# A change to a kernel

A Trainium2 kernel in raw Bass. Each change is traced through the code before it is run; then its result is given, and at the end why.

## The inputs

From the reference program:

~~~python
D_MODEL = 1024
BATCH = 1
SEQ = 512
DEPTH = 2
HEAD_DIM = 64
H_A = D_MODEL // HEAD_DIM
KV_A = 4
G_A = H_A // KV_A
WINDOW_A = 128
BLOCK_A = 128
H_B = D_MODEL // HEAD_DIM
DILATED_GROUPS = ((128, 1), (512, 4), (2048, 16))
N_GROUPS_B = len(DILATED_GROUPS)
BLOCK_B = 64
D_FF = -(-8 * D_MODEL // (3 * 256)) * 256
RMS_EPS = 1e-6
NEG = -1e30
DEPTH_2 = 1
CTX_LEN = 256
GRID_W = 64
H_M = 8
D_HM = 64
W_M = H_M * D_HM
H_R = 8
D_HR = 64
W_R = H_R * D_HR
MIX_W = W_M + W_R
W_LORA = 64
A_LORA = 64
G_LORA = 128
CONV_K = 3
CONV_CH = 2 * W_M + 3 * W_R
SECTION_WIDTHS = (W_M, W_M, W_R, W_R, W_R, W_M, W_M, 4 * H_M, W_LORA, W_LORA, A_LORA, G_LORA)
IN_COLS = sum(SECTION_WIDTHS)
SPLIT_POINTS = tuple(int(v) for v in np.cumsum(SECTION_WIDTHS)[:-1])
CHUNK = 64
N_GROUPS = 4
E_PER_GROUP = 8
N_EXPERTS = N_GROUPS * E_PER_GROUP
TOP_K_IN_GROUP = 2
D_EXPERT = 512
MOE_BLOCK = 256
ALPHA = (2.0 * DEPTH_2) ** 0.25
BETA = (8.0 * DEPTH_2) ** -0.25
DECAY_SCALE = math.exp(-0.5)
def setup_inputs(seed=0):
    out = dict(first_inputs(seed))
    for name, value in second_inputs(seed + 1).items():
        if name != "x":
            out[name + "_2"] = value
    return out
def setup_inputs(seed=0):
    import zlib
    import numpy as np
    out = dict(_drawn_inputs(seed))
    spreads = {}
    factors = {'norm_mix': 3.337,
     'sink_a': 21.344,
     'ctx_2': 3.955,
     'c_ctx_2': 3.542,
     'm_bias_i_2': 14.157,
     'm_bias_f_2': 2.698,
     'm_norm_w_2': 4.641,
     'r_kk_2': 138.409,
     'r_ka_2': 3.158,
     'r_norm_w_2': 4.119,
     'r_norm_b_2': 19.394,
     'ln2_b_2': 2.823,
     'rt_g_b_2': 19.681,
     'rt_e_b_2': 14.563}
    for name, (base, spread) in spreads.items():
        noise = np.random.default_rng([zlib.crc32(name.encode()), seed]).standard_normal(out[name].shape)
        drawn = base * np.exp(spread * noise) if base else spread * noise
        out[name] = jnp.asarray(drawn.astype(out[name].dtype))
    for name, factor in factors.items():
        out[name] = (out[name] * factor).astype(out[name].dtype)
    return out
~~~

## The kernel

This version passes the check below. Parts that the changes do not touch are left out, as marked.

~~~python
from contextlib import ExitStack
import numpy as np
import concourse.bass as bass
from concourse import mybir
F32 = mybir.dt.float32
F32R = mybir.dt.float32r
U32 = mybir.dt.uint32
FLAG = mybir.dt.bfloat16
ALU = mybir.AluOpType
ACT = mybir.ActivationFunctionType
AX = mybir.AxisListType
P = 128
# ... lines 13 to 71 left out
    def feed(self, sp, units, ahead=RING, first=0, rounds=0, between=None):
# ... lines 73 to 103 left out
class Core:
    def __init__(self, nc):
        self.nc, self.retired = nc, []
    def semaphores(self, name, names):
        fresh = [self.nc.alloc_semaphore(f"{name}_{n}") for n in names]
        if self.retired:
            self.nc.clear_and_free_semaphores(self.retired)
        self.retired = fresh
        return fresh
class Normed:
# ... lines 114 to 119 left out
    def use(self, semaphores):
        n = len(self.NAMES)
        (self.h_hi_ready, self.h_lo_ready, self.summed, self.mean_ready, self.root_ready, self.rstd_ready, self.turned,
         self.columns_ready) = semaphores[:n]
        if self.fresh:
            self.sq = Squares(self.c, self.x, self.squares, semaphores[n:n + 2])
        return semaphores[len(self.names()):]
# ... lines 127 to 173 left out
class Squares:
    NAMES = ("squared", "added_up")
    def __init__(self, c, x, tmp, semaphores):
        self.c, self.x, self.tmp = c, x, tmp
        self.squared, self.added = semaphores
# ... lines 179 to 190 left out
def ffn_stage(nc, c, w, h, x, gain, name, next_gain=None, ahead=1, rows=()):
    with ExitStack() as ctx:
# ... lines 193 to 198 left out
        squares, added_up, gated, up_ready, z_added, sums_done, *rest = c.semaphores(
# ... lines 200 to 205 left out
        with nc.Block() as block:
            @block.sync
            def _(sp):
                if rows:
                    rows_stored = nc.alloc_semaphore("rows_stored")
                    def store_rows():
                        for to, of in rows:
                            sp.dma_start(to, of, allow_slow_non_contiguous=True).then_inc(rows_stored, 16)
# ... lines 214 to 315 left out
class ContextNorm:
# ... lines 317 to 319 left out
        self.c, self.src, self.parts, self.rows, self.scale, self.shift, self.kept = c, src, parts, rows, scale, shift, kept
        self.squares = parts[1][:, :, :].bitcast(F32)
    def use(self, semaphores):
        (self.summed, self.mean_ready, self.centered, self.squared, self.square_summed, self.var_ready, self.root_ready, self.rstd_ready,
         self.scaled, self.placed, self.hi_ready, self.lo_ready, self.stored) = semaphores
# ... lines 325 to 374 left out
def out_stage(nc, c, w, o, parts, x, name, kept=None, context=None):
    BANKS = 7 if context else 8
    with ExitStack() as ctx:
        chunk_done, added, o_hi_ready, o_ready, x_back, squared, added_up, *more = c.semaphores(
# ... lines 379 to 462 left out
def project_a_stage(nc, c, w, h, x, x_of, ident, gain, q, k_, v, scale, constants):
    KVC = 2
    bank = c.bank
    with ExitStack() as ctx:
        normed = Normed(ctx, nc, c, x, h, gain, "proj_a", columns=1, fresh=True)
        fresh = c.semaphores("proj_a", normed.names() + ("chunk_done", "copied", "v_done", "v_copied", "scale_loaded",
                                                        "constants_loaded"))
        chunk_done, copied, v_done, v_copied, scale_loaded, constants_loaded = normed.use(fresh)
        with nc.Block() as block:
            @block.sync
            def _(sp):
# ... lines 474 to 480 left out
                for to, of in constants:
                    sp.dma_start(to, of).then_inc(constants_loaded, 16)
# ... lines 483 to 554 left out
class Modulation:
# ... lines 556 to 562 left out
        self.spread, self.pick, self.rows = sb("spread", [P, DC, ADA_WIDE]), sb("pick", [P, ADA_WIDE]), sb("rows", [P, self.n_out * P])
    def use(self, semaphores):
        self.cleared, self.spread_ready, self.pick_ready, self.rows_turned, self.strips_added, self.mod_ready, self.mod1_ready = semaphores
# ... lines 566 to 583 left out
        rows = self.rows[:, :].rearrange("p (m q i) -> p q m i", q=ADA_TILES, i=ADA_WIDE)
# ... lines 585 to 603 left out
def attention_stage(nc, c, w, items, name, sink, project=None, modulation=None):
# ... lines 605 to 610 left out
    with ExitStack() as ctx:
# ... lines 612 to 616 left out
        (scores_done, biased, negtop_ready, sink_shifted, prob_ready, sunk_ready, total_ready, rden_ready, prob_scaled,
         turned, probT_ready, out_done, out_copied, pair_chunk_done, pair_chunk_copied, *more) = c.semaphores(name, (
# ... lines 619 to 643 left out
        def chunks_after(i):
            if not project or i >= N:
                return []
            pair, j = i // in_pair + 1, i % in_pair
# ... lines 648 to 837 left out
        rows = [slice(half * DH, (half + 1) * DH) for half in range(2)]
# ... lines 839 to 851 left out
        rows = [slice(half * DH, (half + 1) * DH) for half in range(2)]
# ... lines 853 to 864 left out
class ProjectB:
# ... lines 866 to 870 left out
    def copy(self, eng, w, pair, j, done, copied):
# ... lines 872 to 880 left out
        if j % 2 == 0:
            eng.scalar_tensor_tensor(out=dst, in0=src, scalar=self.scale[:, pair:pair + 1], in1=rstd, op0=ALU.mult, op1=ALU.mult).then_inc(copied, 1)
        else:
            eng.tensor_tensor(dst, src, rstd, ALU.mult).then_inc(copied, 1)
def values_b_stage(nc, c, w, h, x, gain, v, dist, constants):
    with ExitStack() as ctx:
        normed = Normed(ctx, nc, c, x, h, gain, "v_b", columns=2)
        whole_dist = ctx.enter_context(nc.sbuf_tensor("whole_dist", [P, TT, T + 2 * P], F32))
        copied_act, copied_dve, dist_loaded, dist_ready, constants_loaded = normed.use(c.semaphores(
# ... lines 890 to 892 left out
        with nc.Block() as block:
            @block.sync
            def _(sp):
                sp.dma_start(whole_dist[:, :, :], dist[1]).then_inc(dist_loaded, 16)
                for to, of in constants:
                    sp.dma_start(to, of).then_inc(constants_loaded, 16)
# ... lines 899 to 956 left out
MC = DM // P
NH = 8
CTX = 256
TA = CTX + T
# ... lines 961 to 972 left out
E_GROUPS, E_EACH = 4, 8
# ... lines 974 to 978 left out
class Entry:
# ... lines 980 to 986 left out
    def use(self, semaphores):
        (self.zeroed, self.mean_ready, self.floor_ready, self.power_ready, self.power_root_ready, self.x_scale_ready, self.centered, self.squared,
         self.square_summed, self.var_ready, self.var_root_ready, self.scale_ready, self.scaled, self.placed, self.h_hi_ready, self.h_lo_ready,
         self.x_ready, self.loaded, self.stored) = semaphores
    def load(self, sp):
        for to, of in self.loads:
            sp.dma_start(to, of).then_inc(self.loaded, 16)
# ... lines 994 to 1057 left out
SIDE = (0, 32)
GR = 40
# ... lines 1060 to 1070 left out
class Gates:
# ... lines 1072 to 1077 left out
        g.bm, g.rows = self.b, (self.low, self.reset, self.m)
    def use(self, semaphores):
        (self.dve_step, self.neg_ready, self.exp_ready, self.ln_ready, self.pre_ready, self.post_ready, self.turned, self.cleared) = semaphores
# ... lines 1081 to 1089 left out
    def of(self, x):
# ... lines 1091 to 1101 left out
    def scan_forward(self, dve):
        side = slice(0, 32)
        self.step(dve.tensor_tensor_scan(self.m[side, :], self.low[side, :], self.u.li[side, :], 0.0, ALU.add, ALU.max), False)
        self.step(dve.tensor_tensor_scan(self.b[side, :], self.reset[side, :], self.low[side, :], 0.0, ALU.mult, ALU.add), False)
    def scan_backward(self, dve):
        side = slice(32, GR)
# ... lines 1108 to 1112 left out
    def edges(self, dve):
# ... lines 1114 to 1117 left out
        for d in range(2):
            side = slice(SIDE[d], SIDE[d] + NH)
# ... lines 1120 to 1127 left out
    def finish(self, dve):
        g, small = self.g, self.small
        def tiles(x):
            return x[0:GR, :].rearrange("p (j t) -> p j t", t=P)
        self.step(dve.tensor_tensor(tiles(g.inter), tiles(self.b), small[:, 0, :].unsqueeze(2).broadcast_to([GR, TAT, P]), ALU.add), False)
        self.step(dve.tensor_tensor(tiles(self.reset), tiles(self.low), small[:, 1, :].unsqueeze(2).broadcast_to([GR, TAT, P]), ALU.add))
        dve.tensor_scalar(self.of(self.m), self.of(self.m), -1.0, None, ALU.mult).then_inc(self.pre_ready, 1)
    def logarithm(self, act):
        b = self.b[0:GR, :]
        act.wait_ge(self.neg_ready, 1)
        act.activation(b, b, ACT.Exp).then_inc(self.exp_ready, 1)
        act.wait_ge(self.exp_ready, 1)
# ... lines 1140 to 1151 left out
def project_in_stage(nc, c, w, h, u, pads, entry, gates, constants):
    items = [("mixed", 0), ("lw", 0), ("lg", 0)] + [("mo", m) for m in range(MC)] + [("conv", m) for m in range(CONV_CHUNKS)]
    CONV_FIRST = len(items) - CONV_CHUNKS
    chunk_done, copied, convolved, v_copied_act, v_copied_dve, silu_done, ones_written, constants_loaded, blank, *rest = c.semaphores(
# ... lines 1156 to 1174 left out
    with nc.Block() as block:
        @block.sync
        def _(sp):
# ... lines 1178 to 1182 left out
            for to, of in constants:
                sp.dma_start(to, of).then_inc(constants_loaded, 16)
# ... lines 1185 to 1224 left out
        def _(act):
# ... lines 1226 to 1233 left out
            for n, (kind, m) in enumerate(items):
# ... lines 1235 to 1258 left out
                elif kind == "mixed":
# ... lines 1260 to 1262 left out
                    for dst, at in ((u.li, 0), (u.lf, 64)):
                        for side in SIDE:
                            to, of = slice(side, side + NH), slice(at + side, at + side + NH)
# ... lines 1266 to 1330 left out
def gates_stage(nc, c, u, g, constants):
    cols_copied, spread, spread_copied, constants_loaded = c.semaphores("gates", ("cols_copied", "spread", "spread_copied", "constants_loaded"))
    with nc.Block() as block:
        @block.sync
        def _(sp):
            for to, of in constants:
                sp.dma_start(to, of).then_inc(constants_loaded, 16)
            sp.wait_ge(constants_loaded, 16 * len(constants))
        @block.tensor
        def _(pe):
            for d in range(2):
                for mm in range(MC):
# ... lines 1343 to 1347 left out
                    pe.matmul(c.wide[n % 2][:, T:T + TAT], u.pair[:, n, :], g.inter[:, end:TA:P],
# ... lines 1349 to 1360 left out
def mlstm_stage(nc, c, u, g, hsum):
    with ExitStack() as ctx:
# ... lines 1363 to 1371 left out
        (k_turned, k_copied, kw_ready, gain_done, state_step, bm_spread, masked, exp_ready, qk_done, sc_ready, out_done,
         den_step, h_ready, h_added, sq_ready, square_summed, safe_ready) = c.semaphores("ml", (
             "k_turned", "k_copied", "kw_ready", "gain_done", "state_step", "bm_spread", "masked", "exp_ready", "qk_done",
# ... lines 1375 to 1380 left out
        shown = list(first_of)
        assert shown[0] == MC
        BM, QK, OUT, GAIN = c.bank[0:2], c.bank[2:4], c.bank[4:6], c.bank[6:8]
        with nc.Block() as block:
            @block.tensor
            def _(pe):
# ... lines 1387 to 1412 left out
                scores(shown[0])
                for n, (d, p, t) in enumerate(steps):
                    if n < shown[0]:
# ... lines 1416 to 1419 left out
                    if t >= 2:
                        for q in range(2):
                            pe.wait_ge(sc_ready, first_of[n] + q + 1)
                        if n != shown[-1]:
                            scores(shown[shown.index(n) + 1])
                        i, lt = first_of[n], (t - 2) * P
                        pe.wait_ge(state_step, 2 * n)
                        if n == shown[0]:
# ... lines 1428 to 1450 left out
            def _(act):
# ... lines 1452 to 1459 left out
                for i, (n, d, t, q) in enumerate(groups):
                    act.wait_ge(masked, 4 * (i + 1))
                    act.activation(expo[:, i % 2, :, :], expo[:, i % 2, :, :], ACT.Exp).then_inc(exp_ready, 1)
# ... lines 1463 to 1465 left out
            def _(dve):
# ... lines 1467 to 1481 left out
                def weigh(n):
                    for q in range(2):
                        i = first_of[n] + q
                        dve.wait_ge(exp_ready, i + 1)
# ... lines 1486 to 1492 left out
                for n, (d, p, t) in enumerate(steps):
                    following = shown[shown.index(n) + 1] if n in shown[:-1] else None
# ... lines 1495 to 1502 left out
                    if n == 0:
                        mask(shown[0])
                    if n == shown[0] - 1:
                        weigh(shown[0])
# ... lines 1507 to 1539 left out
LEVELS = 7
def rwkv_prepare_stage(nc, c, u, r, f, rates_of, mask_loads, ident, begun):
    N = 2 * MC
    RB = 2
    with ExitStack() as ctx:
# ... lines 1545 to 1548 left out
        lw = u.lw, nc.alloc_sbuf_tensor_at("rp_lw1", [P, TA], F32, offset=c.x_at + 4 * (RB * (TA + TAT * (P + 1)) + 4))
        up = nc.alloc_sbuf_tensor_at("rp_up", [P, RB, TA], F32, offset=c.x_at)
        down = nc.alloc_sbuf_tensor_at("rp_down", [P, RB, TAT, P + 1], F32, offset=c.x_at + 4 * RB * TA)
        out = nc.alloc_sbuf_tensor_at("rp_out", [P, RB, TAT, 4, P], F32, offset=c.ring_at)
        small_at = c.ring_at + 4 * (RB * TAT * 4 * P + 3 * DM)
        edges = nc.alloc_sbuf_tensor_at("rp_edges", [P, 2, 2, MC, TAT], F32, offset=small_at)
        one_ka = nc.alloc_sbuf_tensor_at("rp_one_ka", [P, MC], F32, offset=small_at + 4 * 4 * MC * TAT)
        early = nc.alloc_sbuf_tensor_at("rp_early", [P, RB * TAT * 4 * P], F32, offset=c.ring_at)
        rk = r.bonus
        grown = early[:, 2 * TA + 2 * T:2 * TA + 2 * T + MC * TA].rearrange("p (m t) -> p m t", t=TA)
        heads = early[:, 2 * TA + 2 * T + MC * TA:2 * TA + 2 * T + MC * TA + MC * P].rearrange("p (m q) -> p m q", q=P)
        lowrank = r.lowrank
        (z_done, sg_ready, kap_ready, a_done, a_ready, grown_ready, rn_ready, heads_ready,
         spread, kh_ready, kmod_ready, rk_ready, minus_ready, bonus_done, bonus_ready, g_done, g_ready, turned, v_copied, rates_loaded, summed,
         edges_ready, exp_ready, m_done, masks_loaded, one_ka_ready, gain_step, edge_ready, gain_ready, lw_ready) = c.semaphores("rp", (
             "z_done", "sg_ready", "kap_ready", "a_done", "a_ready", "grown_ready",
             "rn_ready", "heads_ready", "spread", "kh_ready", "kmod_ready", "rk_ready", "minus_ready", "bonus_done", "bonus_ready", "g_done",
             "g_ready", "turned", "v_copied", "rates_loaded", "summed", "edges_ready", "exp_ready", "m_done",
             "masks_loaded", "one_ka_ready", "gain_step", "edge_ready", "gain_ready", "lw_ready"))
        col = lambda name, m: c.cols[:, COLS[name] + m:COLS[name] + m + 1]
        rr, kk, rv = (u.conv[:, n * MC:(n + 1) * MC, :] for n in (2, 3, 4))
        order = [(m, d) for m in range(MC) for d in range(2)]
        weights1, since = rates[:, 0:DM], rates[:, DM:].rearrange("p (d t) -> p d t", d=2)
        own, other = (slice(1, P + 1), slice(0, P)), (slice(0, P), slice(1, P + 1))
        def tiles(x):
            return x.rearrange("p (j t) -> p j t", t=P)
        def halves(x):
            return x.rearrange("p (h j) t -> p h j t", h=2)
        def sums(i):
            return c.wide[i % 2][:, :].rearrange("p (h x) -> p h x", h=2)[:, :, 0:3 * (P + 2)].rearrange("p h (j t) -> p h j t", t=P + 2)
        with nc.Block() as block:
            @block.sync
            def _(sp):
                sp.dma_start(rates[:, :], rates_of).then_inc(rates_loaded, 16)
                for to, of in mask_loads:
                    sp.dma_start(to, of).then_inc(masks_loaded, 16)
                for i, (m, d) in enumerate(order):
                    sp.wait_ge(m_done, i + 1)
                    first = ORDER[d][0]
                    if i == 1:
                        sp.wait_ge(g_done, MC)
                    sp.dma_start(f.first[d][:, m, :, :], out[:, d, first, :, :]).then_inc(f.first_here[d], 16)
                    if first > 0:
                        sp.dma_start(f.scratch[d, 0:first, :, m].rearrange("t p a x -> p t a x"), out[:, d, 0:first, :, :]).then_inc(f.stored[d], 16)
                    sp.dma_start(f.scratch[d, first + 1:TAT, :, m].rearrange("t p a x -> p t a x"), out[:, d, first + 1:TAT, :, :]).then_inc(f.stored[d], 16)
                sp.wait_ge(masks_loaded, 16 * len(mask_loads))
            @block.gpsimd
            def _(pool):
                pool.tensor_copy(lw[1][64:P, :], lw[0][64:P, :]).then_inc(lw_ready, 1)
                pool.memset(lw[1][0:64, :], 1.0).then_inc(lw_ready, 1)
                pool.wait_ge(lw_ready, 1)
                pool.memset(lw[0][64:P, :], 1.0).then_inc(lw_ready, 1)
                pool.wait_ge(masks_loaded, 16 * len(mask_loads))
                pool.wait_ge(turned, TAT)
                pool.wait_ge(bonus_ready, MC)
                for y in begun:
                    pool.tensor_copy(y, ident.unsqueeze(1).broadcast_to([P, 2 * MC, DH]))
            @block.tensor
            def _(pe):
                def z(n):
                    j, d = n // 2, n % 2
                    if n == 0:
                        pe.wait_ge(rates_loaded, 16)
                        pe.wait_ge(lw_ready, 3)
                    if n >= 4:
                        pe.wait_ge(sg_ready, n - 3)
                    pe.matmul(c.bank[n % 4][:, :], lw[d][:, j * P:(j + 1) * P], (lowrank[:, 0, :], weights1)[d], start=True, stop=True).then_inc(z_done, 1)
                def summed_up(i):
# ... lines 1617 to 1619 left out
                    else:
                        pe.wait_ge(exp_ready, i - 1)
# ... lines 1622 to 1693 left out
            def _(act):
# ... lines 1695 to 1701 left out
                def exponents(i):
                    m, d = order[i]
                    act.wait_ge(summed, i + 1)
                    if i >= RB:
                        act.wait_ge(m_done, i - RB + 1)
                    act.activation(halves(down[:, i % RB, :, own[d]]), sums(i)[:, :, :, 0:P], ACT.Exp, scale=-DECAY)
                    act.activation(halves(down[:, i % RB, :, P * d:P * d + 1]), sums(i)[:, :, :, P:P + 1], ACT.Exp, scale=DECAY)
                    act.copy(edges[:, d, :, m, :].rearrange("p e (h j) -> p e h j", h=2),
                             sums(i)[:, :, :, P:P + 2].rearrange("p h j e -> p e h j")).then_inc(edges_ready, 1)
                    act.activation(halves(tiles(up[:, i % RB, :])), sums(i)[:, :, :, 0:P], ACT.Exp, scale=DECAY).then_inc(exp_ready, 1)
# ... lines 1712 to 1719 left out
                act.wait_ge(one_ka_ready, 1)
# ... lines 1721 to 1746 left out
                act.wait_ge(edge_ready, 2)
                act.activation(f.gain[:, :, :, :], f.gain[:, :, :, :], ACT.Exp, scale=-DECAY).then_inc(gain_ready, 1)
            @block.vector
            def _(dve):
# ... lines 1751 to 1755 left out
                def keys(m):
                    dve.wait_ge(grown_ready, m + 1)
                    dve.tensor_tensor(r.kmod[:, m, :], grown[:, m, :], kk[:, m, :], ALU.mult).then_inc(kmod_ready, 1)
                    dve.wait_ge(kmod_ready, m + 1)
                    dve.scalar_tensor_tensor(out=rk[:, m, :], in0=rr[:, m, CTX:TA], scalar=col("r_bonus", m), in1=r.kmod[:, m, CTX:TA],
                                             op0=ALU.mult, op1=ALU.mult).then_inc(rk_ready, 1)
                def minus(m):
                    dve.wait_ge(kh_ready, m + 1)
                    dve.wait_ge(grown_ready, m + 1)
                    dve.scalar_tensor_tensor(out=r.a[:, m, :], in0=r.a[:, m, :], scalar=-1.0, in1=r.kh[:, m, :], op0=ALU.mult,
                                             op1=ALU.mult).then_inc(minus_ready, 1)
# ... lines 1767 to 1769 left out
                step = chain_of(dve, gain_step)
                def gain(d):
                    step(dve.tensor_tensor(f.gain[:, d, :, :], edges[:, d, 1, :, :], edges[:, d, 0, :, :], ALU.subtract))
                    pairs = list(zip(ORDER[d], ORDER[d][1:]))
                    for now, then in pairs:
                        add = dve.tensor_tensor(f.gain[:, d, :, now:now + 1], f.gain[:, d, :, now:now + 1], edges[:, d, 0, :, then:then + 1], ALU.add)
                        if (now, then) == pairs[-1]:
                            add.then_inc(edge_ready, 1)
                        else:
                            step(add)
                dve.tensor_scalar(one_ka[:, :], c.cols[:, COLS["r_ka"]:COLS["r_ka"] + MC], -1.0, 1.0, ALU.mult, ALU.add).then_inc(one_ka_ready, 1)
# ... lines 1781 to 1791 left out
                minus(2)
                keys(3)
                minus(3)
                dve.wait_ge(minus_ready, MC)
                for i, (m, d) in enumerate(order):
                    x = out[:, i % RB, :, :, :]
                    if i == N - 1:
                        dve.wait_ge(edges_ready, N - 1)
                        gain(0)
                    dve.wait_ge(exp_ready, i + 1)
# ... lines 1802 to 1808 stand in the diff
                    if 1 <= i <= MC:
                        bonus(i - 1)
                dve.wait_ge(edges_ready, N)
                gain(1)
SLOTS = 4
def rwkv_stage(nc, c, r, f, masks, hsum, mixed, mo, room):
    with ExitStack() as ctx:
        def sb(n, shape, dt=F32):
            return ctx.enter_context(nc.sbuf_tensor(f"rw_{n}", shape, dt))
        both = range(2)
        G = [nc.alloc_sbuf_tensor_at("rw_G0", [P, 2, NH, 4 * P], F32, offset=room.ring_at), sb("G1", [P, 2, NH, 4 * P])]
# ... lines 1820 to 1824 left out
        def F(p, d):
            if p == 0:
                return f.first[d]
            return F0[:, p % 2, :, :, :] if d == 0 else (f.first[1], F1)[p % 2]
# ... lines 1829 to 1834 left out
        names = ("loaded0", "loaded1", "au_done", "filled", "x_started", "pair_done", "pair_masked", "xt_started", "q_done", "q_ready",
                 "xx_done", "x_ready", "diagonal_ready", "cleared", "tm_done", "tm_copied", "base_done", "base_ready", "u_done",
                 "u_ready", "y_done", "y_added", "gain_done", "s2_ready", "s_ready", "baseT_done", "baseT_ready")
        fresh = c.semaphores("rw", [f"{n}{d}" for n in names for d in both] + ["norm_step", "var_ready", "root_ready", "normed", "turned", "mixed",
                                                                               "x_taken"])
        loaded = fresh[0:2], fresh[2:4]
        (au_done, filled, x_started, pair_done, pair_masked, xt_started, q_done, q_ready, xx_done, x_ready, diagonal_ready, cleared,
# ... lines 1842 to 1845 left out
        side = [c.bank[4:6], c.bank[6:8]]
        half = [slice(0, DH), slice(DH, P)]
        LAST = LEVELS - 1
        def tile(p, d):
            return ORDER[d][p]
# ... lines 1851 to 1864 left out
        with nc.Block() as block:
            @block.sync
            def _(sp):
                for p in range(TAT):
                    for d in both:
# ... lines 1870 to 1875 left out
                        sp.dma_start(F(p, d)[:, :, :, :] if d else F0[:, p % 2, :, :, :], f.scratch[d, tile(p, d)]).then_inc(loaded[p % 2][d], 16)
            @block.gpsimd
            def _(pool):
                def fill(p, d):
# ... lines 1880 to 1882 left out
                    for y in (X, XT):
                        pool.tensor_copy(y[d][:, p % 2, :, :], masks.ident[:, :].unsqueeze(1).broadcast_to([P, NH, DH])).then_inc(filled[d], 1)
# ... lines 1885 to 1890 left out
                pool.tensor_copy(XT[1][:, 0, :, :], masks.ident[:, :].unsqueeze(1).broadcast_to([P, NH, DH])).then_inc(filled[1], 2)
# ... lines 1892 to 1909 left out
            def _(pe):
                def starts(p, d):
# ... lines 1912 to 1919 left out
                    for h in range(NH):
                        rows, m = half[h % 2], h // 2
                        for b in both:
                            mm = pe.matmul(side[d][h % 2][half[1 - b], m * DH:(m + 1) * DH], F(p, d)[rows, m, 0, half[b]],
                                           F(p, d)[rows, m, 2, half[b]], start=True, stop=True)
                    mm.then_inc(au_done[d], 1)
                def pairs(p, d, m):
                    if m == 0:
                        pe.wait_ge(x_started[d], 2 * (p + 1))
                    else:
                        pe.wait_ge(pair_masked[d], p * NH + 2 * m)
                    for h in (2 * m, 2 * m + 1):
# ... lines 1932 to 1946 stand in the diff
                    if k == 1:
                        pe.wait_ge(x_started[d], 2 * (p + 1))
                        pe.wait_ge(pair_masked[d], p * NH + 4 * g + 4)
                    else:
                        pe.wait_ge(x_ready[d], step_no(p, k - 1, g) + 1)
                    if n + d >= 1:
                        pe.wait_ge(q_ready[1 - d], n + d)
                    for e in range(4):
                        h = 4 * g + e
                        dst = QB[:, e * DH:(e + 1) * DH]
                        if k < LAST:
                            for b in both:
                                mm = pe.matmul(dst[half[b]], G[1 - p % 2][half[1 - b], d, h, half[b]], X[d][half[1 - b], p % 2, h, :], start=True, stop=True)
                        else:
                            a = source(d)
                            mm = pe.matmul(dst[half[1 - a]], G[1 - p % 2][half[1 - a], d, h, half[1 - a]], X[d][half[1 - a], p % 2, h, :], start=True, stop=True)
# ... lines 1963 to 1984 left out
                def turn(p, d):
                    pe.wait_ge(pair_masked[d], min(p + 2, TAT) * NH)
                    for a in both:
                        for m in range(MC):
                            mm = pe.transpose(side[d][a][:, m * P:(m + 1) * P], F(p, d)[:, m, 2 + a, :], c.ident[:, :])
                        mm.then_inc(tm_done[d], 1)
                def chain(p, d, part):
                    t = tile(p, d)
                    pairs_of_heads = [(m, [(a, half[a], slice((2 * m + a) * DH, (2 * m + a + 1) * DH)) for a in both]) for m in range(MC)]
                    if part == 0:
                        if p < TAT - 1:
                            pe.wait_ge(tm_copied[d], 2 * (p + 1))
                        else:
                            pe.wait_ge(pair_masked[d], TAT * NH)
                        pe.wait_ge(s_ready[d], p + 1)
                        for m, heads in pairs_of_heads:
                            for a, rows, hs in heads:
                                pe.matmul(side[d][0][rows, m * P:(m + 1) * P], S[d][rows, m, :], F(p, d)[rows, m, 0, :], start=m == 0, stop=False)
                        for m, heads in pairs_of_heads:
                            for a, rows, hs in heads:
                                mm = pe.matmul(side[d][0][rows, m * P:(m + 1) * P], r.vtm[:, t, hs], G[1 - p % 2][:, d, 2 * m + a, 2 * P:3 * P], start=False, stop=m == MC - 1)
                        mm.then_inc(baseT_done[d], 1)
                    elif part == 1:
                        pe.wait_ge(baseT_ready[d], p + 1)
                        for m in range(MC):
                            mm = pe.transpose(side[d][1][:, m * P:(m + 1) * P], baseT[d][:, m, :], c.ident[:, :])
                        mm.then_inc(base_done[d], 1)
                    elif part == 2:
# ... lines 2013 to 2017 left out
                        for h in range(NH):
                            for b in both:
                                mm = pe.matmul(side[d][h % 2][half[b], h // 2 * DH:(h // 2 + 1) * DH], full[d][:, h, half[b]], base[d][:, h, :],
                                               start=True, stop=True)
                        mm.then_inc(u_done[d], 1)
                    else:
                        pe.wait_ge(u_ready[d], 2 * p + 2)
                        if t >= 2:
                            for m, heads in pairs_of_heads:
                                for a, rows, hs in heads:
                                    pe.matmul(side[d][0][rows, m * P:(m + 1) * P], S[d][rows, m, :], F(p, d)[rows, m, 1, :], start=m == 0, stop=False)
                            for m, heads in pairs_of_heads:
                                for a, rows, hs in heads:
                                    pe.matmul(side[d][0][rows, m * P:(m + 1) * P], r.vtm[:, t, hs], G[1 - p % 2][:, d, 2 * m + a, 3 * P:4 * P], start=False, stop=False)
                                for a, rows, hs in heads:
                                    mm = pe.matmul(side[d][0][rows, m * P:(m + 1) * P], U[d][:, place(2 * m + a), :], G[1 - p % 2][:, d, 2 * m + a, P:2 * P],
                                                   start=False, stop=m == MC - 1)
                            mm.then_inc(y_done[d], 1)
                        if p < TAT - 1:
                            for m, heads in pairs_of_heads:
                                ms = slice(m * DH, (m + 1) * DH)
                                for a, rows, hs in heads:
                                    pe.matmul(side[d][1][rows, ms], tm[d][:, 0, hs], U[d][:, place(2 * m + a), :], start=True, stop=False)
                                for a, rows, hs in heads:
                                    mm = pe.matmul(side[d][1][rows, ms], tm[d][:, 1, hs], r.vtm[:, t, hs], start=False, stop=True)
                            mm.then_inc(gain_done[d], 1)
                def turn_hidden():
                    pe.wait_ge(normed, TT)
                    for m in range(MC):
                        for t in range(TT):
                            mm = pe.transpose(side[m // 2][m % 2][:, t * P:(t + 1) * P], hsum[:, t, m * P:(m + 1) * P], c.ident[:, :])
# ... lines 2049 to 2089 left out
            def _(dve):
                for d in both:
                    dve.memset(S[d][:, :, :], 0.0).then_inc(s_ready[d], 1)
                def start_x(p, d):
                    dve.wait_ge(au_done[d], p + 1)
                    if p > 0:
                        dve.wait_ge(filled[d], filled_by(p, d))
                    for a in both:
                        dve.copy_predicated(X[d][:, p % 2, a:NH:2, :], masks.level[:, d, 0, :].unsqueeze(1).broadcast_to([P, MC, DH]),
                                            by_four(side[d][a], 0)).then_inc(x_started[d], 1)
                def mask_pairs(p, d, m):
                    if p == 1 and m == 0 and d == 0:
                        for e in both:
                            dve.wait_ge(f.stored[e], 16 * MC * (1 + (ORDER[e][0] > 0)))
# ... lines 2104 to 2110 stand in the diff
                        if p == 0 and d == 1 and g == 0:
                            dve.wait_ge(filled[1], filled_by(0, 1))
                        for b in both:
                            dve.copy_predicated(XT[d][half[b], p % 2, group(g), :],
                                                masks.level[half[1 - b], 1 - d, 0, :].unsqueeze(1).broadcast_to([DH, 4, DH]),
                                                G[1 - p % 2][half[1 - b], d, group(g), half[b]]).then_inc(xt_started[d], 1)
                def grow(p, k, d, g):
                    dve.wait_ge(xx_done[d], step_no(p, k, g) + 1)
                    if k < LAST:
                        dve.copy_predicated(X[d][:, p % 2, group(g), :], masks.level[:, d, k, :].unsqueeze(1).broadcast_to([P, 4, DH]),
                                            by_four(XB, 0)).then_inc(x_taken, 1)
                        dve.copy_predicated(XT[d][:, p % 2, group(g), :], masks.level[:, 1 - d, k, :].unsqueeze(1).broadcast_to([P, 4, DH]),
# ... lines 2123 to 2128 left out
                def finish(p, d):
# ... lines 2130 to 2132 left out
                    if t >= 2:
                        dve.wait_ge(y_done[d], sum(q >= 2 for q in ORDER[d][:p + 1]))
                        y, part = mixed[:, MC:, (t - 2) * P:(t - 1) * P], side[d][0].rearrange("p (m t) -> p m t", t=P)
# ... lines 2136 to 2140 left out
                    if p < TAT - 1:
                        dve.tensor_tensor(S2[d][:, :, :], S[d][:, :, :], by_four(side[d][1], 0), ALU.add).then_inc(s2_ready[d], 1)
# ... lines 2143 to 2161 left out
                def mix_hidden(m):
                    dve.wait_ge(turned, MC)
                    dve.scalar_tensor_tensor(out=mixed[:, m, :], in0=side[m // 2][m % 2], scalar=c.cols[:, COLS["m_norm_w"] + m:COLS["m_norm_w"] + m + 1],
# ... lines 2165 to 2200 left out
            def _(act):
# ... lines 2202 to 2208 left out
                def carry_turned(p, d):
                    for a in both:
                        act.wait_ge(tm_done[d], 2 * p + a + 1)
                        act.copy(tm[d][:, a, :], side[d][a]).then_inc(tm_copied[d], 1)
                def carry(p, d, part):
                    if part == 0:
                        act.wait_ge(baseT_done[d], p + 1)
                        act.copy(baseT[d], side[d][0].rearrange("p (m t) -> p m t", t=P)).then_inc(baseT_ready[d], 1)
                    elif part == 1:
                        act.wait_ge(base_done[d], p + 1)
                        act.copy(base[d][:, :, :], side[d][1].rearrange("p (h e) -> p h e", e=DH)).then_inc(base_ready[d], 1)
                    else:
                        act.wait_ge(u_done[d], p + 1)
                        for a in both:
                            act.copy(U[d][:, group(a), :], by_four(side[d][a], 0)).then_inc(u_ready[d], 1)
# ... lines 2224 to 2244 left out
class HeadNorm:
# ... lines 2246 to 2253 left out
    def use(self, semaphores):
        n = len(self.NAMES)
        (self.heads_ready, self.summed, self.centered, self.squared, self.square_summed, self.var_ready, self.root_ready, self.rstd_ready,
         self.gain_ready, self.spread, self.shift_ready, self.scaled, self.gained, self.mixed_ready, self.x_back) = semaphores[:n]
        return semaphores[n:]
# ... lines 2259 to 2275 left out
    def vector(self, dve):
# ... lines 2277 to 2291 left out
        for m in range(MC):
# ... lines 2293 to 2295 left out
            dve.wait_ge(self.gain_ready, m + 1)
# ... lines 2297 to 2303 left out
    def scalar(self, act):
# ... lines 2305 to 2309 left out
        for m in range(MC):
            act.activation(self.gain[:, m, :], self.g[:, m, :], ACT.Copy, scale=self.col("r_norm_w", m)).then_inc(self.gain_ready, 1)
class RowNorm:
# ... lines 2313 to 2315 left out
    def use(self, semaphores):
        self.norm_step, self.measured, self.root_ready = semaphores[:3]
        return semaphores[3:]
# ... lines 2319 to 2334 left out
def route_stage(nc, c, w, o, x, kept, g, bonus, rows, hT, consts, loads, route, tokens, tail_loads, tail_loaded, tail_rows, pair_rows, out, places):
    NR = E_GROUPS + EXPERTS
    rt, rt_bias, iota, earlier, pairs = consts
    with ExitStack() as ctx:
# ... lines 2339 to 2344 left out
        oh, pick, own = sb("oh", [P, TT, E_GROUPS]), sb("pick", [P, TT, E_GROUPS, E_EACH]), sb("own", [P, TT, E_EACH])
# ... lines 2346 to 2354 left out
        fresh = c.semaphores("route", list(RowNorm.NAMES) + list(HeadNorm.NAMES) + [
# ... lines 2356 to 2367 left out
        before, total = counts[:, 0:TT * EXPERTS], counts[:, TT * EXPERTS:]
        logits, SLOTS_AT = c.bank[2][:, 0:TT * NR], c.bank[1][:, 0:2 * P]
        TURN = c.wide[0], c.wide[2]
        with nc.Block() as block:
            @block.sync
            def _(sp):
# ... lines 2374 to 2378 left out
                for to, of in loads:
                    sp.dma_start(to, of).then_inc(loaded, 16)
                w.feed(sp, U_OUT2)
                sp.wait_ge(x_turned, 2 * TT)
                for to, of in tail_loads:
                    sp.dma_start(to, of).then_inc(tail_loaded, 16)
# ... lines 2385 to 2393 left out
                def tile(t, halves, first_k, last_k):
                    for k in range(first_k, last_k):
                        if k >= MC:
                            pe.wait_ge(head.mixed_ready, k - MC + 1)
                        unit = w.arrived(pe, 0, k // 2)
                        for half in halves:
                            b = k % 2 * D + half * T
                            mm = pe.matmul(c.bank[2 * t + half][:, :], o[:, k, t * P:(t + 1) * P], unit[:, b:b + T], start=(k == 0), stop=(k == DC - 1))
                        if t == TT - 1 and k % 2 == 1:
                            mm.then_inc(w.used, 1)
                    return mm
# ... lines 2405 to 2480 left out
            def _(dve):
                head.vector(dve)
                dve.wait_ge(blank_ready, 1)
# ... lines 2484 to 2536 left out
                dve.wait_ge(exp_ready, 1)
# ... lines 2538 to 2574 left out
            def _(act):
                head.scalar(act)
                act.wait_ge(blank_ready, 1)
# ... lines 2578 to 2597 left out
                act.activation(eg[:, :, :], eg[:, :, :], ACT.Exp).then_inc(exp_ready, 1)
# ... lines 2599 to 2611 left out
class Tail:
    def __init__(self, sb, route, both, rows, rows_loaded, pair_rows, out, squares, semaphores):
        self.route, self.x, self.both, self.rows, self.rows_loaded, self.pair_rows, self.out = route, route.normed, both, rows, rows_loaded, pair_rows, out
        (*self.loaded, self.grown, self.shared, self.combined, self.summed, self.squared, self.mean_ready, self.root_ready, self.finished, self.placed,
         self.stored) = semaphores
# ... lines 2617 to 2687 left out
def experts_of(nc, c, w, route, tokens, pair_rows, tail_rows, rows_loaded, out, sb, places, tokens_stored, logits_done, blank_ready, semaphores):
# ... lines 2689 to 2694 left out
    rows, results = route.tokens, at("results", "results", [P, 2, D])
# ... lines 2696 to 2699 left out
    (gathered0, gathered1, gathered2, gathered3, scattered0, scattered1, index_ready, hi_ready, unit_used, x_turned, x_hi_ready, x_ready, silu_ready,
     hidden_ready, h_turned, h_hi_ready, h_ready, low_read, high_read, rounds_ready, slots_ready, *of_tail) = semaphores
# ... lines 2702 to 2741 left out
    def gpsimd(pool):
        pool.memset(blank[:, :], 0.0).then_inc(blank_ready, 1)
# ... lines 2744 to 2747 left out
        pool.wait_ge(blank_ready, 1)
# ... lines 2749 to 2824 left out
    def scalar(act):
        act.wait_ge(blank_ready, 1)
# ... lines 2827 to 2918 left out
def second_block(nc, c, w, a, x, mod, mod1, mod_rows, ctx_parts, out, upto, dump):
    with ExitStack() as block_ctx:
# ... lines 2921 to 2932 left out
        with ExitStack() as mixer_ctx:
# ... lines 2934 to 2950 left out
            with ExitStack() as in_ctx:
# ... lines 2952 to 3001 left out
                masks, wide = Bag(), 2 * 4 * P + 2 * (LEVELS - 1) * DH + DH
# ... lines 3003 to 3069 left out
        rows = [(mod_rows[n].rearrange("(k p) -> p k", p=P), source[:, part * DC:(part + 1) * DC, 0])
                for n, source, part in ((GATE1, mod, 2), (SHIFT2, mod, 3), (SCALE2, mod1, 4), (GATE2, mod, 5))]
# ... lines 3072 to 3091 left out
def program(nc, a, out, upto=99, dump=None):
    with ExitStack() as ctx:
# ... lines 3094 to 3102 left out
        c.wide = [ctx.enter_context(nc.psum_tensor(f"wide{i}", [P, 1024], F32)) for i in range(4)]
# ... lines 3104 to 3155 left out
        for half in range(2):
# ... lines 3157 to 3181 left out
def distances():
# ... lines 3183 to 3186 left out
    own = np.abs(i - np.arange(P)[None, :])
# ... lines 3188 to 3197 left out
def mixer_constants():
    pair = np.zeros((P, 8, P), np.float32)
# ... lines 3200 to 3204 left out
    before = [i[:, None] < i[None, :], i[:, None] > i[None, :]]
# ... lines 3206 to 3225 left out
def arrays_of(i):
# ... lines 3227 to 3229 left out
    of = lambda name: i[name + "_2"][0].reshape(-1)
# ... lines 3231 to 3273 left out
~~~

## The check

Each version is built for the chip and then run in the instruction-level simulator with its race detector on. The run must end, and the outputs must be finite and agree with the reference within bounds. A version can fail by a data race, a semaphore race, a deadlock, NaN or inf, wrong values, a read of memory that it has not written, or a refusal by the build. The simulator fills memory that was never written with NaN and refuses most reads of bytes that still belong to an earlier tile.

## Change 1, to the kernel above

~~~diff
--- before.py
+++ after.py
@@ -1802,7 +1802,7 @@
                     if i >= RB:
                         dve.wait_ge(f.stored[i % RB], 16 * (i // RB) * (1 + (ORDER[i % RB][0] > 0)))
                         dve.wait_ge(f.first_here[i % RB], 16 * (i // RB))
-                    dve.tensor_tensor(x[:, :, 1, :], tiles(rr[:, m, :]), down[:, i % RB, :, own[d]], ALU.mult)
+                    dve.tensor_tensor(x[:, 2:, 1, :], tiles(rr[:, m, :])[:, 2:, :], down[:, i % RB, 2:, own[d]], ALU.mult)
                     dve.tensor_tensor(x[:, :, 0, :], tiles(r.kh[:, m, :]), down[:, i % RB, :, other[d]], ALU.mult)
                     dve.tensor_tensor(x[:, :, 2, :], tiles(r.a[:, m, :]), tiles(up[:, i % RB, :]), ALU.mult)
                     dve.tensor_tensor(x[:, :, 3, :], tiles(r.kmod[:, m, :]), tiles(up[:, i % RB, :]), ALU.mult).then_inc(m_done, 1)
@@ -1932,15 +1932,16 @@
                         rows = half[h % 2]
                         for b in both:
                             pe.matmul(side[d][h % 2][half[1 - b], 0:P], F(p, d)[rows, m, 2, half[b]], F(p, d)[rows, m, 0, :], start=True, stop=True)
-                    for h in (2 * m, 2 * m + 1):
+                    shown = tile(p, d) >= 2
+                    for h in (2 * m, 2 * m + 1) if shown else ():
                         rows = half[h % 2]
                         for b in both:
                             pe.matmul(side[d][h % 2][half[b], P:2 * P], F(p, d)[rows, m, 2, half[b]], F(p, d)[rows, m, 1, :], start=True, stop=True)
                     for h in (2 * m, 2 * m + 1):
-                        rows = half[h % 2]
-                        ar = F(p, d)[rows, m, 0:2, :].rearrange("p a t -> p (a t)")
+                        rows, n = half[h % 2], 2 if shown else 1
+                        ar = F(p, d)[rows, m, 0:n, :].rearrange("p a t -> p (a t)")
                         for b in both:
-                            mm = pe.matmul(side[d][h % 2][half[b], 2 * P:4 * P], F(p, d)[rows, m, 3, half[b]], ar, start=True, stop=True)
+                            mm = pe.matmul(side[d][h % 2][half[b], 2 * P:(2 + n) * P], F(p, d)[rows, m, 3, half[b]], ar, start=True, stop=True)
                         mm.then_inc(pair_done[d], 1)
                 def q_step(p, k, d, g):
                     n = step_no(p, k, g)
@@ -2104,7 +2105,12 @@
                             dve.wait_ge(f.first_here[e], 16 * MC)
                     for h in (2 * m, 2 * m + 1):
                         dve.wait_ge(pair_done[d], p * NH + h + 1)
-                        dve.tensor_tensor(G[1 - p % 2][:, d, h, :], side[d][h % 2], masks.pair[:, d, :], ALU.mult).then_inc(pair_masked[d], 1)
+                        if tile(p, d) >= 2:
+                            dve.tensor_tensor(G[1 - p % 2][:, d, h, :], side[d][h % 2], masks.pair[:, d, :], ALU.mult).then_inc(pair_masked[d], 1)
+                        else:
+                            to, of, by = (x.rearrange("p (a t) -> p a t", t=P)[:, 0:4:2, :]
+                                          for x in (G[1 - p % 2][:, d, h, :], side[d][h % 2], masks.pair[:, d, :]))
+                            dve.tensor_tensor(to, of, by, ALU.mult).then_inc(pair_masked[d], 1)
                     if m % 2 == 1:
                         g = m // 2
                         dve.wait_ge(pair_masked[d], p * NH + 4 * g + 4)
~~~

### Trace

1. The diff, hunk by hunk.
- Hunk 1 (`rwkv_prepare_stage`, DVE): part 1 of `out` slot `i % RB` is written for tiles 2 to 5 only. Parts 0, 2, 3 and `m_done` are as before.
- Hunk 2 (`pairs`, PE): for tiles 0 and 1 the matmuls into bank columns `P:2 * P` are skipped, and the last group writes `2 * P:3 * P` instead of `2 * P:4 * P`. `pair_done` keeps its place.
- Hunk 3 (`mask_pairs`, DVE): for tiles 0 and 1 only column blocks 0 and 2 are masked from the bank into `G`. `pair_masked` keeps one increment per head.

2. Hunk 1, shapes. CTX = 256, T = 512 and P = 128 give TA = 768 and TAT = 6. `x[:, 2:, 1, :]` is [128, 4, 128]; `tiles(rr[:, m, :])[:, 2:, :]` is [128, 4, 128]; `down[:, i % RB, 2:, own[d]]` is [128, 4, 128], since `own[d]` is a 128-wide slice of 129. All three are SBUF and start at partition 0, so the Trainium skill's quadrant warning for two SBUF inputs does not arise.

3. Hunk 1, the bytes no longer written. The SP queue still stores whole tiles: `out[:, d, first, :, :]`, `out[:, d, 0:first, :, :]` and `out[:, d, first + 1:TAT, :, :]` (d equals `i % RB`, as order alternates d). For tiles 0 and 1, part 1 is now read without a write through `out`. Is that memory never written?
Per partition, `out` holds 2·6·4·128 = 6144 floats. Slot 0 skips floats 128..255 and 640..767; slot 1 skips 3200..3327 and 3712..3839.
`early` has the same offset `c.ring_at` and the same 6144 floats. `grown` begins at 2·768 + 2·512 = 2560 and runs 3072 floats, to 5632; `heads` ends at 6144. Slot 1's skipped bytes lie in `grown`, and `keys` waits `dve.wait_ge(grown_ready, m + 1)` up to m = 3 before the main loop, so they hold finished results. Slot 0's lie in the first 2·TA floats of `early`; any writer of them is in left-out lines. The address is also the start of the weight ring that earlier stages use, though those lines are left out too. The printed lines therefore prove slot 1 written, while slot 0 stays probable.

4. Does the store race with the earlier writer of those bytes? Before the change the DVE overwrote them at i = 0 and i = 1, so any earlier writer had to be ordered before that DVE instruction. The waits that did this stand before the loop and remain. The store waits `sp.wait_ge(m_done, i + 1)`, raised by the fourth DVE product, which is later on that queue. The old contents are therefore ordered before the DMA. At i = 2 the slot waits on `f.stored` and `f.first_here` remain, and fewer bytes are rewritten. No new overlap appears.

5. Who uses part 1 of tiles 0 and 1 after it travels through `f.scratch` or `f.first`? The printed readers of `F(p, d)` are these.
- `starts` reads parts 0 and 2.
- `turn` reads `2 + a`, thus 2 and 3.
- `chain` part 0 reads part 0.
- `chain` part 3 reads part 1 under `if t >= 2:`.
- `pairs` reads part 1 in the skipped group and in `ar`, now `0:n` with n = 1 for these tiles.
Stale values in part 1 are thus carried by copies but never enter arithmetic in the printed lines.

6. Hunk 2, Python and operands. `for h in (2 * m, 2 * m + 1) if shown else ():` iterates over the conditional expression. `rows, n = half[h % 2], 2 if shown else 1` parses as a pair. For n = 1, `ar` is [64, 128] and the destination `2 * P:3 * P` is [64, 128], so the sizes agree. For n = 2 the destination is `2 * P:4 * P`, as before. The output still lies within one 512-float bank. `mm` is assigned in the last loop, which always runs, so `mm.then_inc(pair_done[d], 1)` has a matmul each time.

7. Hunk 2, counts. At p = 0, h = 0 gives `pair_done` 1 and h = 7 gives 8; in the last trip p = 5, h = 7 gives 48. DVE waits `p * NH + h + 1`: 1, 8, 48. These match whether or not the tile is shown. Completion stays sound: the increment sits on the last matmul for that head, and the Trainium skill's tensor-engine page states that matmuls complete in program order.

8. Do the skipped matmuls leave accumulation bits that a later group needs cleared? `chain` part 0 begins with `start=m == 0` for each row half. Per the Trainium skill's PSUM page, such a first matmul clears the bits of the whole 2 KiB bank over the quadrants it writes; m = 1 to 3 then overwrite on their first pass and accumulate on the second. Rows 0..63 and 64..127 are separate quadrant pairs, each with its own m = 0. Missing earlier bits make no difference. `turn` writes all four 128-column blocks before ACT copies the bank whole, so unwritten columns are not read there.

9. Hunk 3, access patterns. `G[1 - p % 2][:, d, h, :]`, the bank and `masks.pair[:, d, :]` each have 512 columns. After the rearrange they are [128, 4, 128], and `[:, 0:4:2, :]` selects blocks 0 and 2: [128, 2, 128]. `side[d][0].rearrange(...)` is used in `finish`, so the bank supports rearrange, and stepped slices occur in `X[d][:, p % 2, a:NH:2, :]`. One input is PSUM and one SBUF, which VectorE permits; the output is fp32 SBUF. The generator's own `x` shadows nothing needed later.

10. Do blocks 0 and 2 match what PE wrote? In the context tiles the first group writes `0:P` in both row halves (`half[1 - b]`), and the last group writes `2P:3P` in both halves (`half[b]`). All 128 partitions of both blocks are fresh, and blocks 1 and 3 are not read.

11. Who reads blocks 1 and 3 of `G` for such a tile? `chain` part 3 reads `3 * P:4 * P` and `P:2 * P` under `t >= 2`. Part 0 reads `2 * P:3 * P`, which is written. `q_step` and the XT copy use `half[b]`, inside block 0. G1 is a fresh buffer at p = 0, so blocks 1 and 3 may never have been written, but no printed reader touches them then. When p reaches a tile with t >= 2, `mask_pairs` of that same p and d writes all 512 columns into the same `G[1 - p % 2]` before `chain` reads it. Lines 1963 to 1984 and 2013 to 2017 are left out; the printed part 2 consumes `full` and `base`, not `G`.

12. `pair_masked` counts: one increment per head in each branch, so p = 0 ends at 8 and p = 5 at 48. `turn` waits `min(p + 2, TAT) * NH`, `chain` waits `TAT * NH` and `q_step` waits `p * NH + 4 * g + 4`, all reached as before. WAR on the bank is likewise kept, because PE waits `pair_masked[d], p * NH + 2 * m` before rewriting.

13. Weighing. Arithmetic on tiles 0 and 1 loses only results that feed hidden outputs guarded by `t >= 2`. Semaphore counts are unchanged and shapes agree. The riskiest access is the SP store of `out` part 1 for tiles 0 and 1, which now carries bytes not written through `out`. Slot 1 is closed by `dve.wait_ge(grown_ready, m + 1)`. Slot 0 rests on left-out writers of its bytes; a refusal there would be an uninitialised or foreign read. The forecast is a pass, with that read as the residual danger.

Verdict before the run: it passes the check (chance of passing: 75 in 100).

### Result

The version read memory that it had not written, or went out of bounds.

~~~text
RuntimeError: Attempt to read data for sbuf tensor rp_out_13641 (id: 133) accessed memory that's potentially conflicting with
  - ml_sc_12634 (line 2998, 
~~~

## Trying a fix

Steps 3 and 13 name this read. `rp_out` skips part 1 of tiles 0 and 1; the cut message shows bytes last held by `ml_sc` (its line 2998), likely slot 0. Each slot needs one full product at `i < RB`; later rounds can skip, keeping the stores and counts.

~~~diff
--- before.py
+++ after.py
@@ -1803,5 +1803,6 @@
                         dve.wait_ge(f.stored[i % RB], 16 * (i // RB) * (1 + (ORDER[i % RB][0] > 0)))
                         dve.wait_ge(f.first_here[i % RB], 16 * (i // RB))
-                    dve.tensor_tensor(x[:, 2:, 1, :], tiles(rr[:, m, :])[:, 2:, :], down[:, i % RB, 2:, own[d]], ALU.mult)
+                    lo = 0 if i < RB else 2
+                    dve.tensor_tensor(x[:, lo:, 1, :], tiles(rr[:, m, :])[:, lo:, :], down[:, i % RB, lo:, own[d]], ALU.mult)
                     dve.tensor_tensor(x[:, :, 0, :], tiles(r.kh[:, m, :]), down[:, i % RB, :, other[d]], ALU.mult)
                     dve.tensor_tensor(x[:, :, 2, :], tiles(r.a[:, m, :]), tiles(up[:, i % RB, :]), ALU.mult)
~~~

At `i` = 0 and 1 both slots are written whole, before the `m_done` increment that the stores wait for. From `i` = 2 on, part 1 of tiles 0 and 1 repeats finite values of an earlier `m`, which no printed arithmetic reads. No count, wait or allocation changes. The remaining risk is a hidden reader of those parts, or of blocks 1 and 3 of `G`, in left-out lines; that seems small. Chance of passing: 90 in 100.

The patched version passed the check.

The pass confirms that the refused read is gone: part 1 of tiles 0 and 1 is now written through `out` before its first store. The patch cures that read and gives up the narrowing in the first two trips. No printed arithmetic uses the added products, so the patch meets the rule on reads and mends no wrong result. Likely slot 0 was a guess. Hunks 2 and 3 were never run alone; the patched version was not run on a chip.

## Why change 1 failed

The deciding rule, from the check, is that most reads of bytes still belonging to an earlier tensor are refused, and a DMA that only carries them reads them. Before the change, the product over all six tiles wrote part 1 through `out` ahead of `m_done`. By the printed code only the checker objects: no printed computation uses these bytes, so a chip would likely lose nothing (not run).

The trace in hindsight. Step 3 reached the place and closed it wrongly. It found that the SP stores read part 1 "without a write through `out`", then held that the printed lines "prove slot 1 written" because `grown` covers its skipped bytes. That write goes through `rp_early`, a different tensor at the same `c.ring_at`; whether anyone filled the bytes is a weaker question than whether they belong to `rp_out`. For slot 0 the step relied on a writer in left-out lines and called the result "probable".

What was printed sufficed: `out` and `early` are separate `alloc_sbuf_tensor_at` calls, and after the change no printed instruction writes these blocks as `out`, while the stores still read them. Step 13 rests on the same substitution, though it ranked this read as the riskiest.

Step 5 holds: stale values are carried by the copies and enter no printed arithmetic. That does not settle whether the copies may read those bytes. The patched version leaves that arithmetic alone and changes only what the stores find. The numbers in steps 2, 3, 7 and 12 recount correctly.

To carry over. When a change narrows a write into a buffer placed over older tensors, check every remaining whole-buffer read, plain DMA copies included, for bytes no longer written under that buffer's own name, even if no arithmetic uses them.
